# A change to a kernel

A Trainium2 kernel in Tile. Each change is traced through the code before it is run; then its result is given, and at the end why.

## The inputs

From the reference program:

~~~python
D_MODEL = 1024
BATCH = 1
SEQ = 512
DEPTH = 1
HEAD_DIM = 64
SWA_HEADS = 8
SWA_KV_HEADS = 2
SWA_GROUP = SWA_HEADS // SWA_KV_HEADS
WINDOW = 128
DIFF_HEADS = 4
DIFF_VDIM = 2 * HEAD_DIM
BLOCK = 128
D_FF = 2816
CONV_WIDTH = 3
RMS_EPS = 1e-6
NEG_INF = -1e30
SWA_Q = SWA_HEADS * HEAD_DIM
SWA_KV = SWA_KV_HEADS * HEAD_DIM
DIFF_QK = DIFF_HEADS * 2 * HEAD_DIM
DIFF_V = DIFF_HEADS * DIFF_VDIM
IN_COLS = SWA_Q + 2 * SWA_KV + 2 * DIFF_QK + DIFF_V + 2 * D_MODEL
kernel_name = "hybrid_swa_sink_diffattn_alibi_convffn_adaln"
_drawn_inputs = setup_inputs
def setup_inputs(seed: int = 0) -> dict:
    key = jax.random.key(seed)
    ks = jax.random.split(key, 20)
    nrm = lambda k, shape, s: jax.random.normal(k, shape, jnp.float32) * s
    D = D_MODEL
    return {
        "x": nrm(ks[0], (BATCH, SEQ, D), 1.0),
        "c": nrm(ks[1], (BATCH, D), 1.0),
        "w_ada": nrm(ks[2], (DEPTH, D, 6 * D), 0.5 * D ** -0.5),
        "b_ada": nrm(ks[3], (DEPTH, 6 * D), 0.02),
        "norm1_g": 1.0 + nrm(ks[4], (DEPTH, D), 0.02),
        "w_in": nrm(ks[5], (DEPTH, D, IN_COLS), D ** -0.5),
        "swa_sinks": nrm(ks[6], (DEPTH, SWA_HEADS), 1.0),
        "diff_lambda": nrm(ks[7], (DEPTH, 4, HEAD_DIM), 0.1),
        "diff_subln_g": 1.0 + nrm(ks[8], (DEPTH, DIFF_VDIM), 0.02),
        "w_branch_swa": nrm(ks[9], (DEPTH, SWA_Q, D), SWA_Q ** -0.5),
        "w_branch_diff": nrm(ks[10], (DEPTH, DIFF_V, D), DIFF_V ** -0.5),
        "w_out": nrm(ks[11], (DEPTH, D, D), D ** -0.5),
        "norm2_g": 1.0 + nrm(ks[12], (DEPTH, D), 0.02),
        "w_up": nrm(ks[13], (DEPTH, D, 2 * D_FF), D ** -0.5),
        "conv_w": nrm(ks[14], (DEPTH, CONV_WIDTH, D_FF), CONV_WIDTH ** -0.5),
        "conv_b": nrm(ks[15], (DEPTH, D_FF), 0.02),
        "w_down": nrm(ks[16], (DEPTH, D_FF, D), D_FF ** -0.5),
        "final_g": 1.0 + nrm(ks[17], (D,), 0.02),
    }
def setup_inputs(seed=0):
    import zlib
    import numpy as np
    out = dict(_drawn_inputs(seed))
    spreads = {}
    factors = {'norm1_g': 8.0,
     'swa_sinks': 100.505,
     'diff_lambda': 3.973,
     'diff_subln_g': 27.309,
     'norm2_g': 8.0,
     'conv_b': 22.233,
     'final_g': 24.826}
    for name, (base, spread) in spreads.items():
        noise = np.random.default_rng([zlib.crc32(name.encode()), seed]).standard_normal(out[name].shape)
        drawn = base * np.exp(spread * noise) if base else spread * noise
        out[name] = __import__('jax').numpy.asarray(drawn.astype(out[name].dtype))
    for name, factor in factors.items():
        out[name] = (out[name] * factor).astype(out[name].dtype)
    return out
~~~

## The kernel

This version passes the check below. Parts that the changes do not touch are left out, as marked.

~~~python
from contextlib import ExitStack
import concourse.bass as bass
import concourse.tile as tile
from concourse import mybir
from concourse.masks import make_identity
from concourse._compat import with_exitstack
F32 = mybir.dt.float32
F32R = mybir.dt.float32r
AF = mybir.ActivationFunctionType
ALU = mybir.AluOpType
PSUM = bass.MemoryType.PSUM
P = 128
D = 1024
S = 512
KT = D // P
NT = S // P
# ... lines 17 to 24 left out
HP = 100000
# ... lines 26 to 47 left out
def kernel_body(
    ctx: ExitStack,
# ... lines 50 to 69 left out
):
# ... lines 71 to 73 left out
    def pool(name, bufs=1, space=None, stack=ctx):
        kw = {} if space is None else {"space": space}
        return stack.enter_context(tc.tile_pool(name=name, bufs=bufs, reuse_waits="tile", **kw))
    cpool = pool("const")
    big = pool("big")
    wp = pool("w")
    ps = pool("ps", space=PSUM)
    def bank(tag, bufs, shape, name, dt=F32):
# ... lines 82 to 90 left out
    def raw_tile(shape, name):
        return wp.tile(shape, F32, tag="raw", bufs=4, name=name)
    def split_pair(raw, shape, name):
        hi = wp.tile(shape, F32R, tag="whi", bufs=WB, name=name + "_h")
# ... lines 95 to 97 left out
    def split(hi, lo, src):
        nc.scalar.copy(hi, src)
# ... lines 100 to 114 left out
    nc.scalar.activation(warm, warm, AF.Exp)
# ... lines 116 to 140 left out
    def rstd_start(ssq, n, d, wpool, plus=None):
        ms = wpool.tile([P, n], F32, tag="rs_a", bufs=3, name="ms")
        if plus is None:
            nc.vector.tensor_scalar(ms, ssq, 1.0 / d, EPS, ALU.mult, ALU.add)
        else:
            nc.vector.scalar_tensor_tensor(ms, ssq, 1.0 / d, plus, ALU.mult, ALU.add)
# ... lines 147 to 149 left out
    def rstd_end(dst, ms, r0, n, wpool):
        t = wpool.tile([P, n], F32, tag="rs_b", bufs=3, name="rt")
        if n == 1:
            nc.vector.scalar_tensor_tensor(t, r0, r0, ms, ALU.mult, ALU.mult)
# ... lines 154 to 156 left out
        nc.vector.scalar_tensor_tensor(dst, t, -3.0, r0, ALU.add, ALU.mult)
    def rstd_m2(dst, ssq, n, d, wpool, plus=None):
        rstd_end(dst, *rstd_start(ssq, n, d, wpool, plus), n, wpool)
    def parts_of(n):
        a = big.tile([P, 6, S], F32R, tag=f"h{n}A", name=f"hT{n}A")
        b = big.tile([P, 2, S], F32R, tag=f"h{n}B", name=f"hT{n}B")
        return [a[:, k] for k in range(6)] + [b[:, k] for k in range(2)]
    hTh, hTl = parts_of("h"), parts_of("l")
    p1 = ExitStack()
    pp = pool("p1", stack=p1)
    xn = pp.tile([P, NT, D], F32, name="xn")
# ... lines 168 to 178 left out
    for t in range(NT):
        nc.sync.dma_start(xn[:, t], xd[t * P : (t + 1) * P, :])
    for g in groups:
        if g[0]:
            load_ada(g)
        for k in g:
            r = raw_tile([P, 768], f"w0_{k}")
# ... lines 186 to 195 left out
    man = ExitStack()
    man.enter_context(tc.manual_schedule(engines={nc.vector.engine, nc.scalar.engine, nc.tensor.engine}))
    cs = cpool.tile([P, 8], F32, name="cs")
    nc.scalar.activation(cs, pc8, AF.Exp, scale=-1.0)
    nc.vector.tensor_scalar_add(cs, cs, 1.0)
    nc.vector.reciprocal(cs, cs)
# ... lines 202 to 211 left out
    def ac_ops(gi, lo, hi):
        g = groups[gi]
        if lo == 0:
            ac[gi] = [pp.tile([P, 2, len(g) * P], F32, tag=f"ac{b}", bufs=2, name=f"ac{gi}_{b}") for b in range(2)]
        aw = adaw[g[0]]
        for kk in range(lo, hi):
# ... lines 218 to 220 left out
            else:
                nc.vector.scalar_tensor_tensor(a, aw[:, :, kk], cs[:, kk : kk + 1], a, ALU.mult, ALU.add)
# ... lines 223 to 234 left out
    def finish_mod(gi, pas):
        for k, pa in zip(groups[gi], pas):
            m = pp.tile([P, 16], F32, tag="mod", bufs=3, name=f"mod{k}")
            nc.vector.scalar_tensor_tensor(
                m[:, 0:1], pa[:, 0:1], bsc1[:, k : k + 1], n1g[:, k : k + 1], ALU.add, ALU.mult
# ... lines 240 to 252 left out
    def split_hi(k):
        pl, nb = (wp, WB) if k % 2 == 0 else (pp, 2)
        wh = pl.tile([P, 768], F32R, tag="whi", bufs=nb, name=f"w0h{k}")
# ... lines 256 to 258 left out
        nc.scalar.copy(wq, rq)
        nc.scalar.copy(wh[:, 512:768], w0[k][:, 512:768])
# ... lines 261 to 268 left out
    def h_turn(k):
        pts[k] = tbank(f"xt{k}")
        for t in range(NT):
            nc.tensor.transpose(pts[k][:, t * P : (t + 1) * P], xn[:, t, k * P : (k + 1) * P], ident)
    def h_tile(k):
        hf = pp.tile([P, S], F32, tag="hf", bufs=2, name=f"hf{k}")
        for dst in (hTh[k], hf):
            nc.scalar.activation(dst, pts[k], AF.Identity, bias=mods[k][:, 1:2], scale=mods[k][:, 0:1])
# ... lines 277 to 279 left out
    def mm_k(k, part):
        wh, wl = wts[k]
        last = k == KT - 1
        if last and part == 2:
            return
        for i in DONE:
            for p in (1, 2) if last and part else (part,):
                lhs, rhs = ((wh, hTh), (wl, hTh), (wh, hTl))[p]
                nc.tensor.matmul(
                    acc6[i], lhs[:, i * P : (i + 1) * P], rhs[k], start=k == 0 and p == 0, stop=last and p == 2
# ... lines 290 to 295 left out
    rst = pp.tile([P, NT], F32, name="rst")
    half = [None] * NT
    def stat(t):
        sq = pp.tile([P, D], F32, tag="sq", bufs=1, name=f"sq{t}")
        ss = pp.tile([P, 1], F32, tag="ss", bufs=4, name=f"ss{t}")
        nc.scalar.activation(sq, xn[:, t], AF.Square, accum_out=ss)
        half[t] = rstd_start(ss, 1, D, pp)
# ... lines 303 to 309 left out
    for t in range(NT):
# ... lines 311 to 318 left out
    normalise(NT - 1)
    turn(NT - 1)
# ... lines 321 to 323 left out
    def scale_x(t):
        nc.scalar.activation(xn[:, t, HEAD:], xn[:, t, HEAD:], AF.Copy, scale=rst[:, t : t + 1])
    for gi, g in enumerate(groups):
        nxt = groups[gi + 1] if gi + 1 < len(groups) else ()
        for k in nxt:
            split_hi(k)
        if gi == 0:
            for t in range(NT):
                scale_x(t)
        if nxt:
            ac_ops(gi + 1, 0, AC_CUT)
        h_low(g[0])
        if nxt:
            ac_ops(gi + 1, AC_CUT, KT)
        for k in g:
            if k == g[0] and len(nxt) == 1:
                h_turn(nxt[0])
            for part in range(3):
                if part == MOD_AT and k == g[-1] and nxt:
                    pas = reduce_mod(gi + 1)
                    split_lo(nxt[0], 0)
                    finish_mod(gi + 1, pas)
                    split_lo(nxt[0], 1)
                    for n in nxt[1:]:
                        split_lo(n, 0)
                        split_lo(n, 1)
                    for n in nxt:
                        if len(nxt) > 1:
# ... lines 352 to 357 left out
    man.close()
    p1.close()
    at = ExitStack()
    ap = pool("att", stack=at)
    qa = big.tile([P, 4, 2, S], F32R, tag="qa", name="qa")
    ka = big.tile([P, 2, S], F32R, tag="kvA", name="ka")
    va = big.tile([P, 4, P], F32, tag="kvB", name="va")
    outa = [big.tile([P, 4, S], F32R, tag=f"out{g}", name=f"outa{g}") for g in "hl"]
    def evac(hi, lo, src, scale=None):
        if scale is None:
            nc.scalar.copy(hi, src)
            nc.vector.tensor_sub(lo, src, hi.bitcast(F32))
        else:
            nc.scalar.activation(hi, src, AF.Copy, scale=scale)
            nc.vector.scalar_tensor_tensor(lo, src, scale, hi.bitcast(F32), ALU.mult, ALU.subtract)
# ... lines 373 to 377 left out
    vT = ap.tile([P, S], F32, tag="tmp", bufs=2, name="vaT")
    nc.scalar.copy(vT, acc6[5])
    evac_q(1)
    def turn_va():
        pv = tbank("pva")
        for t in range(NT):
            nc.tensor.transpose(pv[:, t * P : (t + 1) * P], vT[:, t * P : (t + 1) * P], ident)
        nc.scalar.copy(va, pv.rearrange("p (t d) -> p t d", t=NT))
# ... lines 386 to 391 left out
    nlam = cpool.tile([P, 1], F32, name="nlam")
    nc.vector.tensor_mul(lp, lamv[:, 0:4:2], lamv[:, 1:4:2])
    nc.vector.reduce_sum(ls, lp, axis=mybir.AxisListType.X)
    nc.scalar.activation(ls, ls, AF.Exp)
    nc.vector.tensor_sub(nlam, ls[:, 1:2], ls[:, 0:1])
    nc.vector.tensor_scalar_add(nlam, nlam, -LAM_INIT)
    nsink = cpool.tile([P, 8], F32, name="nsink")
    nc.vector.tensor_scalar_mul(nsink, sink, -1.0)
    def load_cols(src, col, name):
        r = raw_tile([P, KT, P], name)
# ... lines 402 to 407 left out
    man = ExitStack()
    man.enter_context(tc.manual_schedule(engines={nc.tensor.engine}))
# ... lines 410 to 415 left out
    def fill(n):
        for _ in range(n):
            if not current:
                prefetch()
                if loaded:
                    wts, run = loaded.pop(0)
                    current.append(run(wts))
                    if tick[0]:
                        prefetch()
            if tick[0] == 7:
                prefetch()
            if current:
                try:
                    next(current[0])
                except StopIteration:
                    current.clear()
            for e in list(later):
                e[0] -= 1
                if e[0] <= 0:
                    later.remove(e)
                    e[1]()
            tick[0] += 1
            if tick[0] >= ADA_START and tick[0] % ADA_EVERY == 0:
                next(ada, None)
# ... lines 440 to 450 left out
    def swa_scores(i, blocks):
        if 0 in blocks:
            c = pairs[i] = Pair()
            c.mx, c.nm, c.lsum, c.es = (
                ap.tile([P, 2, NT], F32, tag=t, bufs=2, name=f"{t}{i}") for t in ("mx", "nm", "lsum", "es")
            )
            c.sb = [ap.tile([P, 2, P], F32, tag="st0", bufs=2, name=f"st{i}_0")]
            c.sb += [ap.tile([P, 2, 256], F32, tag="st", bufs=ST, name=f"st{i}_{n}") for n in range(1, NT)]
            c.pT = []
        c = pairs[i]
        sps = {
            (g, j): vbank(f"sw{i}_{g}_{j}").rearrange("p (a q) -> p a q", a=2)
            if len(blocks) == NT and (g, j) == (1, 1) else sbank(f"sw{i}_{g}_{j}", (P, 2, 256))
            for g in sorted({n // 2 for n in blocks}) for j in range(2)
        }
        for n in blocks:
            w = P if n == 0 else 2 * P
            k0 = max(0, n - 1) * P
            qs, ks = slice(n * P, (n + 1) * P), slice(k0, k0 + w)
            mm3_rows([
                (
                    sps[n // 2, j][:, n % 2, :w],
                    [qa[64 * j : 64 * j + 64, i, b, qs] for b in range(2)],
                    [ka[64 * j : 64 * j + 64, b, ks] for b in range(2)],
                )
                for j in range(2)
            ])
        for n in blocks:
            w = P if n == 0 else 2 * P
            for j in range(2):
                with tc.high_priority(offset=HP):
                    c.last = nc.vector.tensor_tensor_reduce(
                        c.sb[n][:, j, :w], sps[n // 2, j][:, n % 2, :w], dsw[:, 256 - w : 256], 1.0, -3e38, ALU.add, ALU.max,
                        c.mx[:, j, n : n + 1],
                    )
    def swa_softmax(i):
        with tc.high_priority(offset=HP):
            c = pairs[i]
            for j in range(2):
                h = i + 4 * j
                slope = 2.0 ** -(h + 1)
                nc.vector.tensor_scalar(c.nm[:, j], c.mx[:, j], -slope, nsink[:, h : h + 1], ALU.mult, ALU.min)
                nc.scalar.activation(c.es[:, j], c.nm[:, j], AF.Exp, bias=sink[:, h : h + 1])
                for n in range(NT):
                    w = P if n == 0 else 2 * P
                    nc.scalar.activation(
                        c.sb[n][:, j, :w], c.sb[n][:, j, :w], AF.Exp, bias=c.nm[:, j, n : n + 1], scale=slope,
                        accum_out=c.lsum[:, j, n : n + 1],
                    )
                nc.vector.tensor_add(c.lsum[:, j], c.lsum[:, j], c.es[:, j])
                nc.vector.reciprocal(c.lsum[:, j], c.lsum[:, j])
                for n in range(NT):
                    w = P if n == 0 else 2 * P
                    nc.vector.tensor_scalar_mul(c.sb[n][:, j, :w], c.sb[n][:, j, :w], c.lsum[:, j, n : n + 1])
    def swa_transpose(i, j):
        c = pairs[i]
        pt = ap.tile([P, 1024], F32, tag="aTh" if j == 0 else "aTl", bufs=2, name=f"pT{i}_{j}")
        for b in range(2):
            wb = 512 if b == 0 else 384
            tp = tbank(f"tp{i}_{j}_{b}")
            for m in range(wb // P):
                kb, n = 2 * b + m // 2, 2 * b + m // 2 + m % 2
                off = (kb - max(0, n - 1)) * P
                nc.tensor.transpose(tp[:, m * P : (m + 1) * P], c.sb[n][:, j, off : off + P], ident)
            with tc.high_priority(offset=HP):
                c.copied = nc.scalar.copy(pt[:, b * 512 : b * 512 + wb], tp[:, :wb])
        c.pT.append(pt)
    def swa_values(i):
        o = vbank(f"oa{i}")
        for kb in (0, 2, 1, 3):
            w = P if kb == 3 else 2 * P
            for j in range(2):
                rows = slice(64 * j, 64 * j + 64)
                nc.tensor.matmul(
                    o[rows, kb * P : kb * P + w], va[:, kb, rows],
                    pairs[i].pT[j][:, kb * 256 : kb * 256 + w],
                    start=kb == 0, stop=kb == 3, tile_position=(0, 64 * j),
                )
        with tc.high_priority(offset=HP):
            evac(outa[0][:, i], outa[1][:, i], o)
    heads = {}
    def add_head(h):
        def q(wts):
            t = heads[h] = ap.tile([P, 6, S], F32R, tag="qkv", bufs=2, name=f"qkv{h}")
            o = fbank(f"pq{h}")
            yield from steps(o, wts, hT, KT)
            evac(t[:, 0], t[:, 1], o, 2.0 ** (2 * h - 1))
        def k(wts):
            t = heads[h]
            o = fbank(f"pk{h}")
            yield from steps(o, wts, hT, KT)
            evac(t[:, 2], t[:, 3], o)
        def v(wts):
            t = heads[h]
# ... lines 545 to 551 stand in the diff
                    nc.tensor.transpose(pv[:, m * P : (m + 1) * P], vT[:, m * P : (m + 1) * P], ident)
                evac(t[:, 4], t[:, 5], pv)
            after(V_LAG, turn)
        for run, col in ((q, COL_QD), (k, COL_KD), (v, COL_VD)):
            units.append((lambda col=col: load_cols(win, col + h * P, f"w{col}_{h}"), run))
    AW = 384
    def diff_scores(*ss):
        ops = []
        for s in ss:
            h, n = divmod(s, NT)
            t = heads[h]
            w = (n + 1) * P
            if n == 0:
                firsts[h] = [sbank(f"sd{h}_{m}", (P, 2, 256)) for m in range(2)]
            sps = [
                firsts[h][m][:, n, :w] if n < 2 else (vbank if n + m == 4 else sbank)(f"sd{h}_{n}_{m}")[:, :w]
                for m in range(2)
            ]
            mm3_rows([
                (
                    sps[m],
                    [t[64 * m : 64 * m + 64, b, n * P : (n + 1) * P] for b in range(2)],
                    [t[64 * m : 64 * m + 64, 2 + b, :w] for b in range(2)],
                )
                for m in range(2)
            ])
            ops.append((s, sps, w))
        for s, sps, w in ops:
            h, n = divmod(s, NT)
            mx = ap.tile([P, 2], F32, tag="dmx", bufs=3, name=f"dmx{h}_{n}")
            pm = []
            for m in range(2):
                st = ap.tile([P, w], F32, tag="st", bufs=ST, name=f"sd{h}_{n}_{m}")
                with tc.high_priority(offset=HP):
                    nc.vector.tensor_tensor_reduce(
                        st, sps[m], ddf[:, 512 - w : 512], 1.0, -3e38, ALU.add, ALU.max, mx[:, m : m + 1]
# ... lines 588 to 609 stand in the diff
            aTs[h] = [ap.tile([P, 1664], F32R, tag=g, bufs=2, name=f"{g}{h}") for g in ("aTh", "aTl")]
        tp = tbank(f"td{h}_{n}")
        for k in range(n + 1):
            nc.tensor.transpose(tp[:, k * P : (k + 1) * P], probs[s][:, k * P : (k + 1) * P], ident)
        hi, lo = (a.rearrange("p (b q) -> p b q", q=P)[:, n : 4 * n + 1 : 3] for a in aTs[h])
        with tc.high_priority(offset=HP):
            evac(hi, lo, tp[:, : (n + 1) * P].rearrange("p (k q) -> p k q", q=P))
    def diff_values(h):
        t, (aTh, aTl) = heads[h], aTs[h]
        o = vbank(f"od{h}")
        for k in range(NT):
            q0 = k * P
            mm3(
                o[:, q0:], t[:, 4, k * P : (k + 1) * P], t[:, 5, k * P : (k + 1) * P],
                aTh[:, k * AW + q0 : k * AW + 512], aTl[:, k * AW + q0 : k * AW + 512],
                k == 0, k == NT - 1,
            )
        sq = ap.tile([P, S], F32, tag="tmp", bufs=2, name=f"sq{h}")
        of = ap.tile([P, S], F32, tag="of", bufs=2, name=f"of{h}")
        nc.scalar.activation(sq, o, AF.Square)
        nc.scalar.activation(of, o, AF.Copy, scale=sublnc)
        def stats():
            pss = tbank(f"pss{h}", (P, NT))
            for n in range(NT):
                nc.tensor.matmul(pss[:, n : n + 1], sq[:, n * P : (n + 1) * P], ones[:, 0:1], start=True, stop=True)
            rs = ap.tile([P, NT], F32, tag="drs", bufs=2, name=f"drs{h}")
            rstd_m2(rs, pss, NT, P, ap)
            def spread():
                rb = tbank(f"rb{h}")
                for n in range(NT):
                    nc.tensor.transpose(rb[:, n * P : (n + 1) * P], rs[:, n : n + 1].to_broadcast([P, P]), ident)
                nc.vector.tensor_mul(of, of, rb)
                split(outd[0][:, h], outd[1][:, h], of)
            after(NORM_LAG, spread)
        after(STAT_LAG, stats)
# ... lines 645 to 651 stand in the diff
        todo = [(idx, hf, k) for idx in range(4) for hf in range(2) for k in range(0, KT, 2)]
        r = ada_load(*todo[0])
        yield
        for (idx, hf, k), job in zip(todo, todo[1:] + [None]):
            nxt = ada_load(*job) if job else None
            if k == 0:
                ac = big.tile([P, S], F32, tag=("sq2", "g2b1")[hf], name=f"arow{idx}{hf}")
            with tc.high_priority(offset=HP // 2) if tick[0] > ADA_EASY else ExitStack():
                for a in range(2):
                    cc = cs[:, k + a : k + a + 1]
                    if k + a == 0:
                        nc.vector.tensor_scalar_mul(ac, r[:, a], cc)
                    else:
                        nc.vector.scalar_tensor_tensor(ac, r[:, a], cc, ac, ALU.mult, ALU.add)
            if k == KT - 2:
                after(ADA_LAG, lambda idx=idx, hf=hf, ac=ac: ada_spread(idx, hf, ac))
            r = nxt
            yield
    def ada_spread(idx, hf, ac):
        pr = tbank(f"pr{idx}{hf}", (P, P))
        for g in range(4):
            gs = slice(32 * g, 32 * g + 32)
            nc.tensor.matmul(
# ... lines 675 to 681 stand in the diff
    pair_w = {}
    def add_gate_a(j):
        def gate(wts):
            o = fbank(f"pga{j}")
            yield from steps(o, wts, hT, KT)
            nc.scalar.activation(ta[:, j], o, AF.Tanh, scale=0.5)
        def load():
            if j % 2 == 0:
                r = raw_tile([P, 4, 2 * P], f"wba{j}")
                for a in range(2):
                    nc.sync.dma_start(
                        r[64 * a : 64 * a + 64],
                        wba[256 * a : 256 * a + 256, j * P : (j + 2) * P].rearrange("(i p) n -> p i n", p=64),
                    )
                pair_w["a"] = split_pair(r, [P, 4, 2 * P], f"wba{j}")
            return pair_w["a"]
        def branch(wts):
            o = fbank(f"pA{j}")
            rhs = [[outa[b][:, k] for k in range(4)] for b in range(2)]
            yield from steps(o, wts, rhs, 4, cl=slice(j % 2 * P, j % 2 * P + P))
            nc.vector.scalar_tensor_tensor(ta[:, j], ta[:, j], 1.0, o, ALU.add, ALU.mult)
        units.append((lambda: load_cols(win, COL_GA + j * P, f"wga{j}"), gate))
        units.append((load, branch))
    pairs, firsts, scored, probs, aTs = {}, {}, {}, {}, {}
    ada = ada_rows()
    add_head(0)
    add_head(1)
    fill(SWA_FILL[0])
    swa_scores(0, (0, 1))
    with tc.issue_after(pairs[0].last.ins):
        fill(SWA_FILL[1])
        swa_scores(0, (2, 3))
    with tc.issue_after(pairs[0].last.ins):
        swa_softmax(0)
        fill(1)
        evac_q(3)
        turn_va()
        fill(SWA_FILL[2] - 1)
    for i in range(SWA_PAIRS):
        more = i + 1 < SWA_PAIRS
        fill(SWA_FILL[3])
        if more:
            swa_scores(i + 1, range(NT))
        swa_transpose(i, 0)
        fill(SWA_FILL[4])
        swa_transpose(i, 1)
        fill(SWA_FILL[5])
        if more:
            with tc.issue_after(pairs[i].copied.ins):
                swa_softmax(i + 1)
        fill(SWA_FILL[6])
        swa_values(i)
        fill(SWA_FILL[7])
    while units or loaded or current:
        fill(1)
    outd = [big.tile([P, 4, S], F32R, tag=f"kv{x}", name=f"outd{x}") for x in "AB"]
    ta = big.tile([P, KT, S], F32, tag="qa", name="ta")
# ... lines 739 to 746 stand in the diff
        if n == 0 and 0 < h < 3:
            add_head(h + 1)
        elif s == 12:
            add_gate_a(2)
            add_gate_a(3)
        fill(DIFF_FILL[1])
        nxt = (s + 1, s + 2) if n % 2 and s < 15 else ()
        if nxt:
# ... lines 755 to 768 stand in the diff
    at.close()
    bp = pool("mlp")
    def gpart(i, shape, name, dt=F32):
        return bp.tile(shape, dt, tag=f"gT{i}", name=name)
    mg = [[bp.tile([P, 2, S], F32R, tag="gx", bufs=5, name=f"mg{i}{b}") for b in "hl"] for i in range(2)]
    mg += [[bp.tile([P, 2, S], F32R, tag="gx", bufs=5, name="mg2h"), bp.tile([P, 2, S], F32R, tag="y", name="mg2l")]]
    mg += [[bp.tile([P, 2, S], F32R, tag="fgb", name="mg3h"), gpart(5, [P, 2, S], "mg3l", F32R)]]
    mgh, mgl = ([mg[k // 2][b][:, k % 2] for k in range(KT)] for b in range(2))
    tdall = gpart(2, [P, 3, S], "tdall")
    tds = {}
    def add_gate_d(j):
        def gate(wts):
            o = fbank(f"pgd{j}")
            yield from steps(o, wts, hT, KT)
            tds[j] = tdall[:, j % 3]
            nc.scalar.activation(tds[j], o, AF.Tanh, scale=0.5)
        units.append((lambda: load_cols(win, COL_GD + j * P, f"wgd{j}"), gate))
    def add_merge(j):
        def load():
            if j % 2 == 0:
                r = raw_tile([P, 4, 2 * P], f"wbd{j}")
                nc.sync.dma_start(r, wbd[:, j * P : (j + 2) * P].rearrange("(i p) n -> p i n", p=P))
                wb = gpart(3, [P, 2, 4, 2 * P], f"wbd{j}", F32R)
                wh, wl = wb[:, 0], wb[:, 1]
                split(wh, wl, r)
                pair_w["d"] = wh, wl
            return pair_w["d"]
        def branch(wts):
            o = sbank(f"pB{j}")
            rhs = [[outd[b][:, k] for k in range(4)] for b in range(2)]
            yield from steps(o, wts, rhs, 4, cl=slice(j % 2 * P, j % 2 * P + P))
            td = tds[j]
            nc.vector.scalar_tensor_tensor(td, td, 1.0, o, ALU.add, ALU.mult)
            nc.vector.tensor_add(td, td, ta[:, j])
            split(mgh[j], mgl[j], td)
        units.append((load, branch))
    for j in range(KT):
        add_gate_d(j)
        if j:
            add_merge(j - 1)
    add_merge(KT - 1)
    while units or loaded or current or later:
        fill(1)
    for _ in ada:
        fill(1)
    while later:
        fill(1)
    man.close()
    def brow(dst, src):
        nc.gpsimd.dma_start(dst, src.partition_broadcast(P))
    TAIL = 3
    xnp = [gpart(i, [P, 2, D], f"xn{i}") for i in range(2)]
    g1b = gpart(4, [P, D], "g1b")
    g1bias = xnp[0][:, 0]
    brow(g1b, mod_rows[0])
    brow(g1bias, b_ada[0, 2 * D : 3 * D])
    nc.vector.tensor_add(g1b, g1b, g1bias)
    nc.vector.tensor_scalar_mul(g1b, g1b, 0.5)
    m2 = bp.tile([40, P], F32, name="m2")
    nc.gpsimd.dma_start(m2[0:16, :], mod_rows[1:3].rearrange("r (a p) -> (r a) p", p=P))
    nc.gpsimd.dma_start(m2[16:32, :], b_ada[0, 3 * D : 5 * D].rearrange("(a p) -> a p", p=P))
    nc.gpsimd.dma_start(m2[32:40, :], norm2_g[0].rearrange("(a p) -> a p", p=P))
    pm2 = tbank("pm2", (P, 40))
    nc.tensor.transpose(pm2, m2, ident[:40, :40])
    c2 = bp.tile([P, 40], F32, name="c2")
    nc.vector.tensor_copy(c2, pm2)
    nc.vector.tensor_add(c2[:, 0:16], c2[:, 0:16], c2[:, 16:32])
    s2c, a2c = c2[:, 0:8], c2[:, 8:16]
    nc.vector.scalar_tensor_tensor(a2c, a2c, 1.0, c2[:, 32:40], ALU.add, ALU.mult)
    nc.vector.tensor_scalar_mul(a2c, a2c, -0.5)
    x1 = big.tile([P, NT, D], F32, tag="qa", name="x1")
    for t in range(NT):
        nc.sync.dma_start(x1[:, t], xd[t * P : (t + 1) * P, :])
    def eight(name):
        return [
            [tbank(name + "0"), tbank(name + "1")],
            [fbank(name + "2"), fbank(name + "3")],
            [sbank(name + "4"), sbank(name + "5")],
            [sbank(name + "6"), vbank(name + "7")],
        ]
    def load_rows(src, k, name, gate):
        r = raw_tile([P, D], name)
# ... lines 851 to 853 left out
    def tok_proj(acc, lh, ll, wts, nk, done, half_done=None):
# ... lines 855 to 865 left out
        for k in range(nk - TAIL):
            for t in range(NT):
                step(k, t)
        for t in range(NT):
            for hfs in ((0,), (1,)) if t == NT - 1 else ((0, 1),):
# ... lines 871 to 875 left out
    bh = big.tile([P, 3, 4, 256], F32R, tag="hhA", name="bh")
    bl = big.tile([P, 3, 4, 256], F32R, tag="hlA", name="bl")
# ... lines 878 to 880 left out
    def add_and_stat(acc, dst, x, wpool, name):
        ss = []
        for hf in range(2):
# ... lines 884 to 886 left out
            s1 = wpool.tile([P, 1], F32, tag="ss2", bufs=8, name=f"ss{name}{hf}")
            nc.scalar.activation(sq, dst[:, sl], AF.Square, accum_out=s1)
            if hf == 0:
                nc.vector.tensor_scalar(s1, s1, 1.0 / D, EPS, ALU.mult, ALU.add)
            ss.append(s1)
        rs = wpool.tile([P, 1], F32, tag="rs2", bufs=4, name=f"rs{name}")
        rstd_m2(rs, ss[1], 1, D, wpool, plus=ss[0])
# ... lines 894 to 899 left out
    early_w = [
        big.tile([P, 2, 4, 256], F32R, tag=g, name=f"early{i}") for i, g in enumerate(("kvA", "kvB", "outh", "outl"))
    ]
    W, R = {}, {}
    def load_raw(dst, blocks):
        nc.sync.dma_start(dst, upblock(*blocks[0]))
        for blk in blocks[1:]:
            nc.gpsimd.dma_start(dst, upblock(*blk), accum_op=ALU.add)
# ... lines 908 to 910 left out
    def load_a(J, h):
        R[J, "a1%d" % (h + 1)] = load_raw(raw_tile([P, 4, 256], f"wa{J}_{h}"), [(J, 0, h)])
# ... lines 913 to 922 left out
    def cast_w(J, name):
        W[J, name] = [
            wp.tile([P, 4, 256], F32R, tag=g, bufs=WB, name=f"{name}_{J}_{g}") for g in ("whi", "wlo")
        ]
        nc.scalar.copy(W[J, name][0], R[J, SRC[name]])
# ... lines 928 to 949 left out
    tt = [
        big.tile([P, 2, 4, 256], F32R, tag=g, name=f"t{i + 1}") for i, g in enumerate(("kvA", "kvB", "outh", "outl"))
    ]
    b11, b21 = (big.tile([P, 4, 256], F32, tag=f"h{g}B", name=f"braw{n}") for g, n in (("h", "11"), ("l", "21")))
# ... lines 954 to 983 left out
    def conv_bias(J, u):
        j = 2 * J + u
        nc.scalar.activation(grow(j), av[J][:, u], AF.Identity, bias=cv[:, 66 + j : 67 + j], scale=cv[:, 44 + j : 45 + j])
    def conv_taps(J, u):
        j, a, cc = 2 * J + u, av[J][:, u], grow(2 * J + u)
        nc.vector.scalar_tensor_tensor(cc[:, 1:], a[:, : S - 1], cv[:, 22 + j : 23 + j], cc[:, 1:], ALU.mult, ALU.add)
        nc.vector.scalar_tensor_tensor(cc[:, 2:], a[:, : S - 2], cv[:, j : j + 1], cc[:, 2:], ALU.mult, ALU.add)
# ... lines 991 to 996 left out
    def behind(J, name):
        o = [] if name == "c22" else psum(J, name)
        g2 = g22[:, J % 2] if name in ("m5", "m7", "c22") else None
        if name == "p1":
            av[J] = big.tile([P, 2, S], F32, tag=("hhB", "hlB")[J % 2], name=f"a{J}")
        a = av[J]
        lo, hi = slice(0, H), slice(H, S)
        for u in range(2):
            cc = grow(2 * J + u)
            if name == "p1":
                nc.scalar.copy(a[:, u, lo], o[u])
            elif name == "m5":
                nc.scalar.copy(g2[:, u], o[u])
            elif name == "m6":
                nc.scalar.copy(a[:, u, hi], o[u])
            elif name == "p2":
                nc.vector.tensor_add(a[:, u, lo], a[:, u, lo], o[u])
            elif name == "m7":
                nc.vector.scalar_tensor_tensor(g2[:, u], g2[:, u], -1.0, o[u], ALU.mult, ALU.subtract)
            elif name == "p3":
                nc.vector.tensor_add(a[:, u, hi], a[:, u, hi], o[u])
            elif name == "p4":
                nc.vector.scalar_tensor_tensor(cc[:, lo], o[u], -1.0, cc[:, lo], ALU.mult, ALU.mult)
# ... lines 1020 to 1026 left out
        for hf in hfs:
# ... lines 1028 to 1030 left out
        for hf in hfs:
# ... lines 1032 to 1037 left out
    def square2(t, hfs=(0, 1)):
        for hf in hfs:
            sq = big.tile([P, S], F32, tag="sq2", name=f"sqo{t}{hf}")
            ssq[t, hf] = bp.tile([P, 1], F32, tag="ss2", bufs=8, name=f"sso{t}{hf}")
            nc.scalar.activation(sq, x1[:, t, hf * S : (hf + 1) * S], AF.Square, accum_out=ssq[t, hf])
    def norm_a(t):
        nc.vector.tensor_scalar(ssq[t, 0], ssq[t, 0], 1.0 / D, EPS, ALU.mult, ALU.add)
# ... lines 1045 to 1052 left out
    def norm_halves(t, rs):
        nc.vector.tensor_scalar_mul(xns[t][:, :S], x1[:, t, :S], rs)
        nc.scalar.activation(xns[t][:, S:], x1[:, t, S:], AF.Copy, scale=rs)
    def turn2(t, g):
        tp = tbank(f"th{t}_{g}", (P, 2, 256))
# ... lines 1058 to 1063 left out
    def mod_one(dst, tp, g, kk, on_vector=False):
        k = 2 * g + kk
        if on_vector:
            nc.vector.tensor_scalar(dst[:, kk], tp[:, kk], a2c[:, k : k + 1], s2c[:, k : k + 1], ALU.mult, ALU.add)
        else:
            nc.scalar.activation(dst[:, kk], tp[:, kk], AF.Identity, bias=s2c[:, k : k + 1], scale=a2c[:, k : k + 1])
    def ks(g):
        return slice(2 * (g % 2), 2 * (g % 2) + 2)
    def early(g, part):
# ... lines 1073 to 1078 left out
        elif part == "hi":
            nc.scalar.copy(hi, src)
        else:
            nc.vector.tensor_sub(lo, src, hi.bitcast(F32))
    def hi_t(i, src, q=slice(0, 4)):
        nc.scalar.copy(tt[i][:, 0, q], src[:, q])
    def lo_t(i, src, q=slice(0, 4)):
        nc.vector.tensor_sub(tt[i][:, 1, q], src[:, q], tt[i][:, 0, q].bitcast(F32))
    for k in range(KT - TAIL):
        for t in range(NT):
            out_step(t, k)
    last = range(KT - TAIL, KT)
    man = ExitStack()
    man.enter_context(tc.manual_schedule(engines={nc.vector.engine, nc.scalar.engine, nc.tensor.engine, nc.gpsimd.engine}))
    V, q0, q1 = nc.vector, ks(0), ks(1)
    def hi_early(i):
        nc.scalar.copy(W[1, f"p{i}"][0], R[1, f"a1{i}"])
# ... lines 1096 to 1100 left out
    for k in last:
# ... lines 1102 to 1108 left out
    for k in last:
# ... lines 1110 to 1117 left out
    for k in last:
# ... lines 1119 to 1121 left out
    out_step(3, last[0], (0,))
    tps = {g: turn2(0, g) for g in (0, 1)}
    for k in last[1:]:
        out_step(3, k, (0,))
    for k in last:
# ... lines 1127 to 1167 left out
    g2b = [big.tile([P, S], F32, tag=f"g2b{hf}", name=f"g2b{hf}") for hf in range(2)]
# ... lines 1169 to 1197 left out
    for q in (q0, q1):
        V.scalar_tensor_tensor(t1n[:, q], t1n[:, q], -1.0, b22[:, q], ALU.mult, ALU.subtract)
        hi_t(1, t1n, q)
    behind(0, "p1")
    nc.scalar.copy(bh[:, 2], b22)
# ... lines 1203 to 1209 left out
    behind(0, "m5")
# ... lines 1211 to 1214 left out
    V.scalar_tensor_tensor(b21, t1n, -1.0, b21, ALU.mult, ALU.subtract)
    cast_w(0, "m7")
    lo_t(2, b12)
    behind(0, "m6")
# ... lines 1219 to 1224 left out
    behind(0, "p3")
# ... lines 1226 to 1229 left out
    behind(0, "p2")
    behind(0, "m7")
    mul_slot(0, "p4")
    behind(1, "p1")
# ... lines 1234 to 1237 left out
    behind(1, "m5")
# ... lines 1239 to 1244 left out
    behind(1, "m6")
# ... lines 1246 to 1253 left out
    behind(0, "c22")
    behind(0, "p4")
    behind(1, "p2")
    low_w(2, "p1")
    mul_slot(2, "p1")
    behind(1, "p3")
# ... lines 1260 to 1263 left out
    behind(1, "m7")
# ... lines 1265 to 1274 left out
    behind(2, "p1")
# ... lines 1276 to 1279 left out
    behind(1, "c22")
    behind(1, "p4")
    cast_w(2, "p2")
    low_w(2, "p2")
    man.close()
    slots = [(J, n) for J in range(2, NPR) for n in ("p1", "m5", "m6", "p2", "m7", "p3", "p4")][1:]
# ... lines 1286 to 1292 left out
    for i, (J, name) in enumerate(slots):
        if i == 20:
            late = ExitStack()
            late.enter_context(tc.manual_schedule(engines={nc.vector.engine, nc.gpsimd.engine}))
        if i in rows_at:
            late = ExitStack()
            late.enter_context(tc.manual_schedule(engines={nc.vector.engine}))
# ... lines 1300 to 1302 left out
        behind(J, name)
        if name == "p3":
            conv(J, 0)
            conv(J, 1)
            behind(J, "c22")
        if i == 20:
# ... lines 1309 to 1313 left out
            late.close()
        if i in rows_at:
# ... lines 1316 to 1320 left out
            late.close()
# ... lines 1322 to 1326 left out
    cbuf = [big.tile([P, 2048], F32, tag=g, name=f"chain_{g}") for g in ("kvA", "kvB", "outh", "outl")]
# ... lines 1328 to 1331 left out
    s2 = big.tile([P, NPR, H], F32, tag="hhA", name="s2")
    s4 = big.tile([P, NPR, H], F32, tag="hlA", name="s4")
    second = {g: big.tile([P, 2, S], F32, tag=t, name=f"b22_{g}") for g, t in enumerate(("hhB", "hlB"))}
# ... lines 1335 to 1341 left out
    def streamed(g):
        r = raw_tile([P, grp[g][1] - grp[g][0], S], f"b21_{g}")
        nc.sync.dma_start(r, wblock(g, 1, 0))
        return r
    def seconds(g):
        if g not in second:
            second[g] = raw_tile([P, grp[g][1] - grp[g][0], S], f"b22_{g}")
# ... lines 1349 to 1374 left out
    def square(t, hf):
        sq = big.tile([P, S], F32, tag="sq2", name=f"sqd{t}{hf}")
        s1 = bp.tile([P, 1], F32, tag="ss2", bufs=8, name=f"ssd{t}{hf}")
        nc.scalar.activation(sq, x1[:, t, hf * S : (hf + 1) * S], AF.Square, accum_out=s1)
        parts[t, hf] = s1
    def stat_start(t):
        a, b = parts[t, 0], parts[t, 1]
        nc.vector.tensor_scalar(a, a, 1.0 / D, EPS, ALU.mult, ALU.add)
# ... lines 1383 to 1391 left out
    def after_pass(name):
        V = nc.vector
        two = range(2)
        if name == "m1":
            for u in two:
                nc.scalar.copy(m1[:, u], dX[u])
# ... lines 1398 to 1406 left out
        elif name == "m7":
# ... lines 1408 to 1411 left out
            for u in two:
                def add(u=u):
                    V.tensor_add(res(2 + u, 1), res(2 + u, 1), e2[:, u])
                    square(2 + u, 1)
                yield add
# ... lines 1417 to 1421 left out
        elif name == "p3":
# ... lines 1423 to 1426 left out
            for u in two:
                def add(u=u):
                    V.tensor_add(res(u, 1), res(u, 1), e[:, u])
                    square(u, 1)
                yield add
            for u in two:
                yield lambda u=u: V.tensor_mul(res(u, 1), res(u, 1), fgb[:, S:])
        elif name == "p2":
            for u in two:
                yield lambda u=u: V.tensor_mul(m1[:, u], dX[u], gate(0))
            for u in two:
                def add(u=u):
                    V.tensor_add(res(u, 0), res(u, 0), m1[:, u])
                    square(u, 0)
                yield add
# ... lines 1442 to 1445 left out
    def last_add(u, sl=slice(0, S)):
        nc.vector.tensor_add(res(2 + u, 0)[:, sl], res(2 + u, 0)[:, sl], m1[:, u, sl])
        sq = big.tile([P, S], F32, tag="sq2", name=f"sqe{u}_{sl.start}")
        s1 = bp.tile([P, 1], F32, tag="ss2", bufs=8, name=f"sse{u}_{sl.start}")
        nc.scalar.activation(sq[:, sl], res(2 + u, 0)[:, sl], AF.Square, accum_out=s1)
# ... lines 1451 to 1453 left out
    def partial(s1, plus=EPS):
        nc.vector.tensor_scalar(s1, s1, 1.0 / D, plus, ALU.mult, ALU.add)
# ... lines 1456 to 1459 left out
    def last_scale2(u, rs, q):
        nc.scalar.activation(res(2 + u, 1), e2[:, u], AF.Copy, scale=rs)
        q.dma_start(od[(2 + u) * P : (3 + u) * P, S:], res(2 + u, 1))
    def last_rows(todo):
        man = ExitStack()
        man.enter_context(
# ... lines 1466 to 1474 left out
        for u in range(2):
            nc.scalar.activation(x1[:, u], x1[:, u], AF.Copy, scale=stat_end(u))
# ... lines 1477 to 1497 left out
        man.close()
    ops = {}
    def prepare(i, g):
        name, _, w_of, a_of, add, extra = passes[i]
        n = grp[g][1] - grp[g][0]
        w = w_of(g)
        wh = wp.tile([P, n, S], F32R, tag="whi", bufs=WB, name=f"{name}wh{g}")
# ... lines 1505 to 1509 left out
        if add is not None:
            nc.gpsimd.dma_start(w, wblock(g, *add), accum_op=ALU.add)
# ... lines 1512 to 1531 left out
    for i in range(len(passes)):
        for g in range(NG):
            prepare(i, g)
            for _ in range(EACH.get(i, (0,) * NG)[g]):
# ... lines 1536 to 1542 left out
        else:
            tasks = after_pass(passes[i][0])
            if i < 2:
                for _ in tasks:
# ... lines 1547 to 1569 left out
~~~

## The check

Each version is built for the chip and then run in the instruction-level simulator with its race detector on. The run must end, and the outputs must be finite and agree with the reference within bounds. A version can fail by a data race, a semaphore race, a deadlock, NaN or inf, wrong values, a read of memory that it has not written, or a refusal by the build. The simulator fills memory that was never written with NaN and refuses most reads of bytes that still belong to an earlier tile. Tile gives a tile its slot at its first write; tiles of one tag take their slots in the order in which the code first writes them, while other ready work may be reordered; a deadlock over slots is found when the kernel is built.

## Change 1, to the kernel above

~~~diff
--- before.py
+++ after.py
@@ -545,7 +545,8 @@
             o = fbank(f"pw{h}")
             yield from steps(o, wts, hT, KT)
             vT = ap.tile([P, S], F32, tag="tmp", bufs=2, name=f"vT{h}")
-            nc.scalar.copy(vT, o)
+            with tc.high_priority(offset=HP):
+                nc.scalar.copy(vT, o)
             def turn():
                 pv = tbank(f"pv{h}")
                 for m in range(NT):
@@ -588,22 +589,28 @@
                     )
                 pm.append(st)
             scored[s] = mx, pm
-    def diff_softmax(s):
+    def diff_softmax(*ss):
         with tc.high_priority(offset=HP):
-            h, n = divmod(s, NT)
-            slope = 2.0 ** (-2 * (h + 1))
-            mx, pm = scored[s]
-            lsum = ap.tile([P, 2], F32, tag="dls", bufs=3, name=f"dls{h}_{n}")
-            nc.vector.tensor_scalar_mul(mx, mx, -slope)
-            for m in range(2):
-                nc.scalar.activation(
-                    pm[m], pm[m], AF.Exp, bias=mx[:, m : m + 1], scale=slope, accum_out=lsum[:, m : m + 1]
-                )
-            nc.vector.reciprocal(lsum, lsum)
-            nc.vector.tensor_mul(lsum[:, 1:2], lsum[:, 1:2], nlam)
-            nc.vector.tensor_scalar_mul(pm[1], pm[1], lsum[:, 1:2])
-            nc.vector.scalar_tensor_tensor(pm[0], pm[0], lsum[:, 0:1], pm[1], ALU.mult, ALU.add)
-            probs[s] = pm[0]
+            for s in ss:
+                nc.vector.tensor_scalar_mul(scored[s][0], scored[s][0], -(2.0 ** (-2 * (s // NT + 1))))
+            behind = ExitStack()
+            for s in ss:
+                h, n = divmod(s, NT)
+                slope = 2.0 ** (-2 * (h + 1))
+                mx, pm = scored[s]
+                lsum = ap.tile([P, 2], F32, tag="dls", bufs=3, name=f"dls{h}_{n}")
+                for m in range(2):
+                    exp = nc.scalar.activation(
+                        pm[m], pm[m], AF.Exp, bias=mx[:, m : m + 1], scale=slope, accum_out=lsum[:, m : m + 1]
+                    )
+                nc.vector.reciprocal(lsum, lsum)
+                nc.vector.tensor_mul(lsum[:, 1:2], lsum[:, 1:2], nlam)
+                nc.vector.tensor_scalar_mul(pm[1], pm[1], lsum[:, 1:2])
+                last = nc.vector.scalar_tensor_tensor(pm[0], pm[0], lsum[:, 0:1], pm[1], ALU.mult, ALU.add)
+                probs[s] = pm[0]
+                behind.enter_context(tc.issue_after(exp.ins))
+                behind.enter_context(tc.issue_after(last.ins))
+            behind.close()
     def diff_transpose(s):
         h, n = divmod(s, NT)
         if n == 0:
@@ -645,7 +652,7 @@
     mod_rows = tc.dram_tile([4, D], F32, name="mod_rows")
     def ada_load(idx, hf, k):
         c0 = (2 + idx) * D + hf * S
-        r = raw_tile([P, 2, S], f"ra{idx}{hf}_{k}")
+        r = big.tile([P, 2, S], F32, tag=("hhB", "hlB")[k // 2 % 2], name=f"ra{idx}{hf}_{k}")
         nc.sync.dma_start(r, wada[k * P : (k + 2) * P, c0 : c0 + S].rearrange("(a p) n -> p a n", p=P))
         return r
     def ada_rows():
@@ -675,7 +682,8 @@
                 pr[gs], ones[:, gs], ac[:, g * P : (g + 1) * P], start=True, stop=True, tile_position=(0, 32 * g)
             )
         row = big.tile([P, P], F32, tag="g2b0", name=f"row{idx}{hf}")
-        nc.scalar.copy(row, pr)
+        with tc.high_priority(offset=HP):
+            nc.scalar.copy(row, pr)
         nc.gpsimd.dma_start(
             mod_rows[idx, hf * S : (hf + 1) * S].rearrange("(g n) -> g n", g=4), row[0:P:32]
         )
@@ -739,8 +747,7 @@
     for j in range(2):
         add_gate_a(j)
     diff_scores(0, 1)
-    diff_softmax(0)
-    diff_softmax(1)
+    diff_softmax(0, 1)
     fill(DIFF_FILL[0])
     for s in range(4 * DIFF_HEADS):
         h, n = divmod(s, NT)
@@ -755,14 +762,13 @@
             diff_scores(*nxt)
         fill(DIFF_FILL[2])
         diff_transpose(s)
-        for z in nxt:
-            diff_softmax(z)
+        diff_softmax(*nxt)
         if n == 0 and h:
             diff_values(h - 1)
             fill(DIFF_FILL[3])
     for j in range(4, KT):
         add_gate_a(j)
-    fill(1)
+    fill(4)
     diff_values(DIFF_HEADS - 1)
     while units or loaded or current:
         fill(1)
~~~

### Trace

1. The hunks in order:
   - `v(wts)`: the copy `vT <- o` gets `high_priority`. It touches tag "tmp" (2 bufs) and one `fbank`.
   - `diff_softmax(*ss)`: the `-slope` multiplies on `mx` come first for all `ss`. Then come the exps, reciprocals and combines, with `issue_after` edges between the two units. Tags are "dmx" (3), "dls" (3) and "st" (ST).
   - `ada_load`: `r` moves from `wp` tag "raw" (4 bufs) to `big` tags "hhB"/"hlB", chosen by `k // 2 % 2`. Shape stays [P, 2, S] F32.
   - `ada_spread`: the copy `row <- pr` gets `high_priority`.
   - Call sites: `diff_softmax(0, 1)` and `diff_softmax(*nxt)`.
   - `fill(1)` becomes `fill(4)` before `diff_values(3)`.

2. Priority on `vT`. The copy reads `o`, which `steps` has filled, and writes "tmp". Its reader is the transpose in `turn`, traced afterwards through `after(V_LAG, turn)`. Priority changes choice among ready work, and the dependency from the last matmul still holds. ScalarE may read PSUM and write SBUF in fp32. Closed.

3. `diff_softmax(0, 1)` by hand.
   - First, `scored[0][0]` is scaled by -(2^-2), since s // 4 = 0. The same factor is used for s = 1. The old slope for h = 0 was 2^(-2·1) = 0.25, negated: identical.
   - For s = 15, h = 3 and the factor is -(2^-8), again identical.
   - With `nxt = (s+1, s+2)`, the pair from s = 3 is (4, 5). Both have h = 1, and their `scored` entries are set by `diff_scores(*nxt)` just before. Pairs never collide with an older unit's `mx`.

4. Could the `issue_after` edges make a cycle?
   - For s = 0, the edges are entered after `last`. Unit 1's two exps wait behind unit 0's second exp on ScalarE. Unit 1's reciprocal, multiplies and combine wait behind unit 0's `last` on VectorE.
   - Unit 0's chain needs only its own `mx` multiply, its exps and `nlam`. The `mx` multiply of unit 1 was traced before any edge. Nothing in unit 0 reads unit 1.
   - Slots: two "dls" are live per call against 3, and two "dmx" against 3. "st" usage by `diff_scores` is unchanged.
   - `behind.close()` ends the contexts. With `nxt = ()` both loops run zero times and the empty stack closes. The local `behind` shadows the later function only inside this body. No cycle.

5. `ada_load`, size first. Tile "hhB" was made in `parts_of`: `b = big.tile([P, 2, S], F32R, tag=f"h{n}B", ...)` with n = "h" or "l". That gives tags "hhB" and "hlB", each 2·512·4 = 4096 bytes per partition. The new tile is also 2·512·4 = 4096. `big = pool("big")` has bufs = 1, so each tag has exactly one slot. SBUF does not grow. The DMA writes F32 data into an F32 tile; VectorE reads it as before. Legal.

6. Who owns those slots when `ada_load` first writes? `hTh, hTl = parts_of("h"), parts_of("l")`, with `[a[:, k] for k in range(6)] + [b[:, k] for k in range(2)]`. So slices k = 6 and 7 of both halves of the normalised input live in "hhB" and "hlB". Are they dead during attention?
   - `steps(o, wts, hT, KT)` runs over KT = 8 in `q`, `k` and `v` of every `add_head`, in `gate` of `add_gate_a`, and in `gate` of `add_gate_d` for j = 0..7. The binding line of `hT` is left out; by name, shape count and role it is the pair (`hTh`, `hTl`), which `mm_k` also reads as `hTh` and `hTl`.
   - The last of these reads is gate d, j = 7, traced well after `at.close()`.
   - The other later users, such as `av[J] = big.tile([P, 2, S], F32, tag=("hhB", "hlB")[J % 2], ...)`, all come after the gates.

7. When does `ada_rows` run? `fill` calls `next(ada, None)` once `tick[0] >= ADA_START` and every ADA_EVERY ticks. Those constants are left out. The structure shows the intent: it is started as `ada = ada_rows()` before `add_head(0)`, is paced inside `fill`, has an `ADA_EASY` threshold, and `for _ in ada` picks up only what is left. There are 4·2·4 = 32 jobs.
   - First trip: job (0,0,0), k = 0, writes "hhB". Second trip: k = 2 writes "hlB", and the VectorE ops on job 0 are traced. Third: k = 4 wants "hhB" again. Fourth: k = 6, "hlB". The fifth call handles k = KT - 2 = 6 and registers `ada_spread(0, 0)`.
   - Trip 5 already needs four loads landed, all in slots held by `hTh` and `hTl`.

8. Does something let the DMA proceed? A slot is given at first write, once the previous tile is released, and the release depends on all its accessors. With one slot per tag, the first `ra00_0` DMA must wait for every matmul that reads hTh[6] and hTh[7], including those traced later, up to gate d 7. In the old code "raw" had four rotating slots, so no such wait existed.

9. Is that wait only late, or circular? VectorE, ScalarE and DMA queues are not under manual order here, so they could slip. TensorE is: `man.enter_context(tc.manual_schedule(engines={nc.tensor.engine}))` stays open until the `man.close()` after the ada drain.
   - `ada_spread` issues `nc.tensor.matmul(pr[gs], ones[:, gs], ac[...])` into that fixed order, ADA_LAG ticks after the fourth job.
   - That matmul needs `ac`, which needs `r`, whose DMA needs "hhB" released. Release needs the remaining `steps` matmuls of q/k/v or gate, which stand behind `ada_spread` on TensorE.
   - The cycle is: PE spread -> VectorE `ac` -> DMA -> slot release -> later PE gate matmul -> PE spread. No schedule breaks it.
   - It would be avoided only if all eight spreads were traced after the last `steps` over `hT`. The hidden ADA_START could in principle say so, but pacing 32 jobs through `fill` would then be pointless.

10. `ada_spread` priority. `row` has tag "g2b0" and is filled from `pr`; its reader, the gpsimd DMA, depends on it. `row[0:P:32]` is as before. No hazard added.

11. `fill(4)` before `diff_values(3)`. Three more ticks of unit work are traced, gates a or branches, into other banks. `diff_values(3)` reads `aTs[3]` and `heads[3]`, both written already. It adds more PE work ahead of it and no dependency back. Fine.

12. Weighing. The softmax reshuffle and priorities hold. The new tags put the ada loads in the single slots of the still-live `hTh`/`hTl` tails. With TensorE in fixed order, the wait closes on itself, and it would be met when the schedule is built, before any value exists. A stale read is less likely, because allocation waits for release. The forecast is a slot deadlock; the residual doubt is the unseen ADA_START and `hT`.

Verdict before the run: it deadlocks (chance of passing: 8 in 100).

### Result

The version deadlocked.

~~~text
DeadlockException: Deadlock detected!
Tile ra00_0_821 (needed by I-822, InstDMACopy from kernel.py::656) is waiting for a slot of tag 'hhB' of pool 'big' (bufs=1); all of that tag's slots are held by hThB_113.
Tile ra00_2_948 (needed by I-949, InstDMACopy from kernel.py::656) is waiting for a slot of tag 'hlB' of pool 'big' (bufs=1); all of that tag's slots are held by hTlB_115.
Tile wga1_h_1416 (needed by I-1418, InstTensorCopy from kernel.py::99) is waiting for a slot of tag 'whi' of pool 'w' (bufs=3); all of that tag's slots are held by w1792_1_h_1071, wba0_h_1410, wga0_h_1403.
Tile w768_3_1895 (needed by I-1896, InstDMACopy from kernel.py::402) is waiting for a slot of tag 'raw' of pool 'w' (bufs=4); all of that tag's slots are held by w1280_2_1644, w1792_2_1650, w768_2_1638, wga1_1414.
If the tiles on a line above must be live at the same time, raise bufs= for their tag or give some of them another tag.
  line 1572, in kernel: with tile.TileContext(nc) as tc:
~~~

## Trying a fix

Steps 6 to 9 found it: ra00_0_821 and ra00_2_948 wait for the single slots that hThB_113 and hTlB_115 still hold. The loads need slots that rotate before the gates end; the `raw` ring gives them, without new space, so only that line returns.

~~~diff
--- before.py
+++ after.py
@@ -653,5 +653,5 @@
     def ada_load(idx, hf, k):
         c0 = (2 + idx) * D + hf * S
-        r = big.tile([P, 2, S], F32, tag=("hhB", "hlB")[k // 2 % 2], name=f"ra{idx}{hf}_{k}")
+        r = raw_tile([P, 2, S], f"ra{idx}{hf}_{k}")
         nc.sync.dma_start(r, wada[k * P : (k + 2) * P, c0 : c0 + S].rearrange("(a p) n -> p a n", p=P))
         return r
~~~

Each ada load then waits only for an earlier `raw` tile, whose readers stand earlier in the code, so the circle through the later gate matmuls is gone. SBUF returns to its old total. The waits on `whi` and `raw` in the message are likely consequences of the blocked TensorE order. The remaining risk is a second fault, in the `issue_after` edges, the raised priorities or `fill(4)`, that the first deadlock hid; none shows a backward dependency in the printed lines. Chance of passing: 85 in 100.

The patched version passed the check.

The run confirms that `r` in "raw" lets the build finish and the check pass; the patched version was not run on a chip. The patch cures the fault and gives up only the separate slots for the ada loads, which share "raw" again. Other hunks passed together, none tested alone. The forecast's "SBUF returns to its old total" is off: by step 5, "SBUF does not grow", so it had never changed. No other free tag shows in the printed lines.

## Why change 1 failed

The rule comes from the message and the code: a one-slot tag cannot serve a new tile whose data an instruction needs that is ordered before the old tile's last reader. Before the change, "raw" protected these lines: its four slots rotate and never hold `hT`, so an ada load did not wait for the later gate matmuls.

On a chip. The build stops while the instructions are being ordered, so no program exists and nothing reaches a chip.

The trace in hindsight. Step 6 found that "hhB" and "hlB" still hold live `hTh` and `hTl`; step 9 decided it by closing the cycle through the fixed TensorE order.

Step 9's "The cycle is" rested on left-out lines: ADA_START, ADA_LAG and the binding of `hT`. The result settles the doubt over early loads, since the message names a waiting ada load together with the load of head 3's `w768_3`, so attention units were still to run. It does not print the spread matmul. Steps 3 and 4 on `diff_softmax` agree with the patched version, which keeps it.

To carry over. When a tile is moved to another tag of a one-buffer pool, list every later-traced reader of the tag's present holder, and check whether any instruction that needs the new tile's data, directly or through other engines, is ordered before one of those readers. Here the spread matmul reads `ac`, not the ada tile itself.
